# A change to a kernel

A Trainium2 kernel in raw Bass. Each change is traced through the code before it is run; then its result is given, and at the end why.

## The inputs

From the reference program:

~~~python
D_MODEL = 2048
BATCH = 1
SEQ = 256
DEPTH = 1
DEC_BATCH = 8
DEC_SEQ = 1
PAST_LEN = 2048
PAGE_SIZE = 128
D_CONV = D_MODEL // 2
CONV_W = 3
N_HEADS = 8
DK = D_MODEL // 32
DV = 2 * DK
QK_W = N_HEADS * 2 * DK
V_W = N_HEADS * DV
ROT_DIM = DK // 4
ROPE_THETA = 500000.0
N_MEM = 256
MEM_HEADS = 4
MEM_HD = D_MODEL // 8
CROSS_W = MEM_HEADS * MEM_HD
N_BRANCH = 3
N_KEYS = 128
N_EXPERTS = N_KEYS * N_KEYS
PEER_HEADS = 8
PEER_TOPK = 16
D_KEY = 256
Q_BLOCK = 128
PEER_BLOCK = 128
EPS = 1e-6
NEG_INF = -1e30
IN_WIDTHS = (D_CONV, D_CONV, D_CONV, QK_W, QK_W, V_W, CROSS_W, N_BRANCH * D_MODEL)
IN_COLS = sum(IN_WIDTHS)
SPLIT_POINTS = tuple(int(s) for s in np.cumsum(IN_WIDTHS)[:-1])
kernel_name = "hybrid_conv_diffattn_mem_peer_step"
~~~

The reference program's inputs, by name, type and shape:

~~~text
x_prompt: float32 [1, 256, 2048]
x_sample: float32 [8, 1, 2048]
mem_prompt: float32 [1, 256, 2048]
cache_k: float32 [1, 160, 128, 8, 128]
cache_v: float32 [1, 160, 128, 8, 128]
page_table: int32 [8, 16]
state_conv: float32 [1, 8, 2, 1024]
cache_mem_k: float32 [1, 8, 256, 4, 256]
cache_mem_v: float32 [1, 8, 256, 4, 256]
norm1_w: float32 [1, 2048]
w_in: float32 [1, 2048, 13312]
conv_w: float32 [1, 3, 1024]
q_norm_w: float32 [1, 64]
k_norm_w: float32 [1, 64]
lambda_q1: float32 [1, 64]
lambda_k1: float32 [1, 64]
lambda_q2: float32 [1, 64]
lambda_k2: float32 [1, 64]
subln_w: float32 [1, 128]
mem_norm_w: float32 [1, 2048]
w_mem_kv: float32 [1, 2048, 2048]
mq_norm_w: float32 [1, 256]
mk_norm_w: float32 [1, 256]
w_conv_out: float32 [1, 1024, 2048]
w_diff_out: float32 [1, 1024, 2048]
w_cross_out: float32 [1, 1024, 2048]
w_o: float32 [1, 2048, 2048]
norm2_w: float32 [1, 2048]
w_peer_q: float32 [1, 2048, 2048]
sub_keys: float32 [1, 2, 128, 128]
peer_u: float32 [1, 16384, 2048]
peer_v: float32 [1, 16384, 2048]
~~~

## The kernel

This version passes the check below. Parts that the changes do not touch are left out, as marked.

~~~python
from contextlib import ExitStack, contextmanager
import numpy as np
import concourse.bass as bass
from concourse import mybir
F32 = mybir.dt.float32
I32 = mybir.dt.int32
U32 = mybir.dt.uint32
ALU = mybir.AluOpType
ACT = mybir.ActivationFunctionType
X = mybir.AxisListType.X
ds = bass.ds
P = 128
D = 2048
KC = D // P
TP, TS = 256, 8
NT = TP + TS
DC = D // 2
BC = DC // P
HEADS, DK, DV = 8, 64, 128
# ... lines 20 to 22 left out
NKEY, PH, TOPK = 128, 8, 16
# ... lines 24 to 26 left out
BLK = 256
NR = 2
# ... lines 29 to 31 left out
        self.eng, self.sem, self.base, self.k = eng, sem, 0, 0
    def run(self, ins):
        ins.then_inc(self.sem, 1)
        self.k += 1
    def settle(self):
        self.eng.wait_ge(self.sem, self.base + self.k)
# ... lines 38 to 43 left out
    def loop(self, n, per):
        base, k = self.base, self.k
        with self.eng.Fori(0, n) as i:
            self.base, self.k = base + (i * per + k), 0
            yield i
            assert self.k == per, f"the body has {self.k} steps, not {per}"
        self.base, self.k = base, k + n * per
def build(nc, A, O):
# ... lines 52 to 62 left out
    peer_u, peer_v = A["peer_u"][0], A["peer_v"][0]
# ... lines 64 to 67 left out
    with ctx:
        def sb(name, shape, dt=F32):
            return ctx.enter_context(nc.sbuf_tensor("sb_" + name, shape, dt))
        def sem(name):
            return ctx.enter_context(nc.semaphore(name))
        ps = ctx.enter_context(nc.psum_tensor("ps", [P, 8, 512], F32))
        wring = sb("wring", [P, NR, KC, BLK])
        bregion = sb("bregion", [P, 4096])
# ... lines 76 to 79 left out
        mkv = sb("mkv", [P, 2, 2 * DC])
        S = sb("S", [P, TS, PAGES, 2 * HEADS])
# ... lines 82 to 87 left out
        oflat = oreg[:, :, :].rearrange("p a b -> p (a b)")
# ... lines 89 to 91 left out
        cflat = conv[:, :, :].rearrange("p a b -> p (a b)")
        PART = 8
        temp = [ring4[:, :, :].rearrange("p a b -> p (a b)"), bregion[:, :]]
        x_rows, h2_rows = rows[:, :, 0:D], rows[:, :, D:2 * D]
        cs_rows = Ad[:, :, :, :].rearrange("p a b c -> p (a b c)")
        n2_w, sk_rows = mkv[:, 0, :], mkv[:, 1, 0:2 * P].rearrange("p (c d) -> p c d", c=2)
        skT = mkv[:, 1, 2 * P:4 * P].rearrange("p (c d) -> p c d", c=2)
        sq_mkv = mkv[:, :, :].rearrange("p a b -> p (a b)")
        kpages = [ring4[:, n, :] for n in range(4)] + [sq_mkv[:, n * DC:(n + 1) * DC] for n in range(4)]
        ring_flat = ring4[:, :, :].rearrange("p a b -> p (a b)")
        scores = cflat[:, 0:3 * 2 * PH * NKEY].rearrange("p (t n) -> p t n", t=3)
        work = S[:, :, :, :].rearrange("p a b c -> p (a b c)")
        colrows, lam4 = work[0:72, 0:P], work[:, P:P + 4 * DK].rearrange("p (a n) -> p a n", a=4)
        mask = work[:, 0:2 * TP].rearrange("p (t n) -> p t n", t=2)
        sg = work[:, 1024:1024 + 2 * NT].rearrange("p (s n) -> p s n", s=2)
# ... lines 107 to 139 stand in the diff
        PV = 2 + PAGES - DP
        weighed = work[:, 0:DC]
        own_heads = [sq_mkv[0:n, o:o + DC] for n, o in ((MH, 2 * DC), (HEADS, 3 * DC))]
        ident = sb("ident", [P, P])
# ... lines 144 to 151 left out
        stat = sb("stat", [P, 64])
# ... lines 153 to 157 left out
        Ad_f, Sm_f = cs_rows, Sm[:, :, :, :].rearrange("p a b c -> p (a b c)")
        tmpm = small[:, 0:3, :].rearrange("p a b -> p (a b)")[:, 0:NT]
        names = """consts x_in x_clear mem_in cols_in st_in small_in lam_in rope_in pt_in x_ss x_scaled xT_full xT_taken
            cols_full cols_ready st_full chunk_full chunk_taken tr_full rows_taken kprod_ready
            scores_clear q_ready qk_stored q_scratch kpage_used token_done conv_ready cs_full cs_rows
            conv_stored sqrt_in sqrt_out mk_ready mkv_stored self_full self_in max_full max_diag mb_full
            exp_in exp_out sum_in sum_full a_ready attn_staged tt_full qk_T s_full sm_ready exp_ready
# ... lines 165 to 170 stand in the diff
        s = {n: sem(n) for n in names}
        w_landed = [sem(f"w_landed{i}") for i in range(NR)]
        bw_landed = [sem(f"bw_landed{i}") for i in range(NR)]
        k_landed = [sem(f"k_landed{i}") for i in range(8)]
# ... lines 175 to 185 stand in the diff
        def _(sp):
            sp.dma_start(colrows[0:16, :], A["norm1_w"][0].rearrange("(k p) -> k p", p=P)).then_inc(s["cols_in"], 16)
            sp.dma_start(colrows[16:32, :], A["mem_norm_w"][0].rearrange("(k p) -> k p", p=P)).then_inc(s["cols_in"], 16)
            sp.dma_start(colrows[32:56, :], A["conv_w"][0].rearrange("w (k p) -> (w k) p", p=P)).then_inc(s["cols_in"], 16)
            sp.dma_start(colrows[56:72, :], A["norm2_w"][0].rearrange("(k p) -> k p", p=P)).then_inc(s["cols_in"], 16)
            sp.dma_start(x_rows[:, 0:2, :], A["x_prompt"][0].rearrange("(t p) d -> p t d", p=P)).then_inc(s["x_in"], 16)
            sp.dma_start(x_rows[0:TS, 2, :], A["x_sample"].rearrange("b t d -> (b t) d")).then_inc(s["x_in"], 16)
            def fetch(r, src, col):
                sp.dma_start(wring[:, r], src[:, :, ds(col, BLK)]).then_inc(w_landed[r], 16)
            def stream(n, src, col, c0, before):
                for r in range(NR):
                    if before:
                        sp.wait_ge(s[before[0]], before[1] - 2 * (NR - 1 - r))
                    fetch(r, src, col + r * BLK)
                with sp.Fori(0, n // NR - 1) as i:
                    for r in range(NR):
                        sp.wait_ge(s["chunk_full"], i * (2 * NR) + (c0 + 2 * r + 2))
# ... lines 203 to 206 left out
            def gate_weights(b, n, r, i=0):
                sp.wait_ge(s["y_full"], i * (2 * NR) + (16 * b + 2 * n - 2))
                fetch(r, w_in, i * (NR * BLK) + (gate_col[b] + n * BLK))
            def branch_weights(b, n, r, i=0):
                sp.dma_start(bwring[:, r], w_br[b][:, :, ds(i * (NR * BLK) + n * BLK, BLK)]).then_inc(bw_landed[r], 16)
            for b in range(3):
                if b == 0:
                    for r in range(NR):
                        sp.wait_ge(s["chunk_full"], C_O - 2 * (NR - 1 - r))
                        fetch(r, w_in, gate_col[b] + r * BLK)
                    sp.wait_ge(s["chunk_full"], C_O)
# ... lines 218 to 224 left out
                    sp.wait_ge(s["attn_done"], 2)
# ... lines 226 to 230 left out
                else:
                    for r in range(NR):
                        gate_weights(b, r, r)
                        branch_weights(b, r, r)
                    with sp.Fori(0, 8 // NR - 1) as i:
                        for r in range(NR):
                            gate_weights(b, NR + r, r, i)
# ... lines 238 to 248 stand in the diff
            st = Steps(pool, s["pool_done"])
# ... lines 250 to 257 stand in the diff
            st_rows = ring4[0:2 * TS, 0, :]
            pool.dma_start(st_rows, A["state_conv"][0].rearrange("b t c -> (b t) c")).then_inc(s["st_in"], 16)
            for dst, name in ((qn_w, "q_norm_w"), (kn_w, "k_norm_w"), (mq_w, "mq_norm_w"), (mk_w, "mk_norm_w")):
                pool.dma_start(dst[:, :], A[name][0:1, :].to_broadcast([P, dst.shape[1]])).then_inc(s["small_in"], 16)
# ... lines 262 to 264 left out
            pool.dma_start(h2_rows[:, 0:2, :], A["mem_prompt"][0].rearrange("(t p) d -> p t d", p=P)).then_inc(s["mem_in"], 16)
            pool.dma_start(rope[:, :, :], rope_tab).then_inc(s["rope_in"], 16)
            st(nc.gpsimd.memset(ident[:, :], 0.0))
# ... lines 268 to 277 left out
            def load_pages(i, g):
                par, half = g // 4 % 2, g % 2
                if g % 4 == 0:
                    b = i * 2 + g // 4
                    pool.wait_ge(s["token_done"], i * 2 + (g // 4 + 1))
                    pool.dma_start(qb[:, par, :], q_dram[ds(b, 1), :].to_broadcast([P, DC])).then_inc(qb_landed[par], 16)
# ... lines 284 to 288 left out
            def multiply_pages(i, g):
                par, half = g // 4, g % 2
# ... lines 291 to 354 left out
            pool.dma_start(x_rows[:, 0:2, :], A["x_prompt"][0].rearrange("(t p) d -> p t d", p=P)).then_inc(s["x_again"], 16)
            pool.dma_start(x_rows[0:TS, 2, :], A["x_sample"].rearrange("b t d -> (b t) d")).then_inc(s["x_again"], 16)
            st(nc.gpsimd.iota(iota_i, pattern=[[1, TOPK]], base=0, channel_multiplier=0))
# ... lines 358 to 361 left out
            pool.dma_start(n2_w, A["norm2_w"][0:1, :].to_broadcast([P, D])).then_inc(s["n2_in"], 16)
            pool.dma_start(sk_rows, A["sub_keys"][0].rearrange("c k d -> k c d")).then_inc(s["sk_in"], 16)
            pool.wait_ge(s["h2_ready"], 1)
            pool.dma_start(h2_dram, h2_rows[0:TS, 2, :]).then_inc(s["h2_scratch"], 16)
# ... lines 366 to 407 stand in the diff
            mm = nc.tensor.matmul
            pe.wait_ge(s["consts"], 1)
            pe.wait_ge(s["cols_in"], 64)
            nc.tensor.transpose(ps[:, 0, 0:72], colrows, ident[0:72, 0:72]).then_inc(s["cols_full"], 1)
            pe.wait_ge(s["st_in"], 16)
            for j in range(BC):
                last = nc.tensor.transpose(ps[:, 1, j * 16:(j + 1) * 16], ring4[0:16, 0, j * P:(j + 1) * P], ident[0:16, 0:16])
            last.then_inc(s["st_full"], 1)
            def transpose_rows(src, k, bank, tiles):
                for t, (first, n) in enumerate(tiles):
                    last = nc.tensor.transpose(ps[:, bank, first:first + n], src[0:n, t, k * P:(k + 1) * P], ident[0:n, 0:n])
                return last
            pe.wait_ge(s["x_scaled"], 1)
            for k in range(KC):
                if k >= 4:
                    pe.wait_ge(s["xT_taken"], k - 3)
                transpose_rows(x_rows, k, 4 + k % 4, TILES).then_inc(s["xT_full"], 1)
            pe.wait_ge(s["xT_taken"], KC)
            def chunk(r, c, n, rhs):
                pe.wait_ge(s["chunk_taken"], n + 1)
                for k in range(KC):
                    last = mm(ps[:, (2 * r + c) % 4, 0:NT], wring[:, r, k, c * P:(c + 1) * P], rhs[:, k, :], start=(k == 0), stop=(k == KC - 1))
                last.then_inc(s["chunk_full"], 1)
            def linear(g0, n_blocks, c0, rhs, turn=None):
                with pe.Fori(0, n_blocks // NR) as i:
                    for r in range(NR):
                        pe.wait_ge(w_landed[r], i * 16 + 16 * (g0 // NR + 1))
# ... lines 435 to 441 left out
            def turner(c0, m0):
                def turn(q, m):
                    pe.wait_ge(s["chunk_taken"], m + (c0 + 4 + 1))
                    pe.wait_ge(s["rows_taken"], m + (m0 + 1))
                    for t, (first, n) in enumerate(TILES):
                        last = nc.tensor.transpose(ps[0:n, 4 + q % 2, t * P:(t + 1) * P], zst[:, q % 2, first:first + n], ident[:, :])
# ... lines 448 to 458 left out
            def conv_state():
                pe.wait_ge(s["conv_ready"], 1)
                pe.wait_ge(s["rows_taken"], 32 + 2)
                for j in range(BC):
                    last = nc.tensor.transpose(ps[0:2 + TS, 4 + j // 4, (j % 4) * P:(j % 4 + 1) * P], conv[:, BC + j, TP - 2:NT], ident[:, :])
# ... lines 464 to 522 left out
            def attention(n_heads, base, w):
# ... lines 524 to 526 left out
                with pe.Fori(0, n_heads // 2) as i:
# ... lines 528 to 536 left out
                    for u in range(2):
                        pe.wait_ge(s["qk_T"], i * 2 + (base + u + 1))
                        T = temp[u][:, 6 * w:6 * w + 1024]
# ... lines 540 to 588 left out
            def columns(i, k, kind):
# ... lines 590 to 592 left out
                for h in range(BC):
                    last = mm(ps[:, 3, ds(i * (4 * BC) + ((1 - kind) * 64 + k * BC + h), 1)], src[:, h * P:(h + 1) * P], ones[0:n, 0:1], start=True, stop=True)
# ... lines 595 to 630 left out
            for k in range(KC):
                if k >= 4:
                    pe.wait_ge(s["h2T_taken"], k - 3)
                transpose_rows(x_rows, k, 4 + k % 4, TILES).then_inc(s["h2T_full"], 1)
            pe.wait_ge(s["h2T_taken"], KC)
            pe.wait_ge(s["sk_in"], 16)
            for c in range(2):
                last = nc.tensor.transpose(ps[:, 6, c * P:(c + 1) * P], sk_rows[:, c, :], ident[:, :])
            last.then_inc(s["sk_full"], 1)
            pe.wait_ge(s["sk_ready"], 1)
            def score(q, m):
                pe.wait_ge(s["chunk_taken"], m + (C_PQ + 4 + 1))
                pe.wait_ge(s["rows_taken"], m + (R_PQ + 1))
                for t, (first, n) in enumerate(TILES):
                    last = mm(ps[0:n, 4 + q % 2, t * P:(t + 1) * P], zst[:, q % 2, first:first + n], skT[:, q % 2, :], start=True, stop=True)
                last.then_inc(s["tr_full"], 1)
            linear(G_PQ, 8, C_PQ, hT, score)
            pe.wait_ge(s["rows_taken"], 64 + 2)
            pe.wait_ge(s["chunk_taken"], 104 + 4)
            pe.wait_ge(s["zero_ready"], 1)
            def add_zero(t, start, stop):
                n = TILES[t][1]
                for q in range(4):
# ... lines 654 to 687 stand in the diff
            A_ = nc.scalar.activation
            act.sem_inc(s["chunk_taken"], 4)
            act.sem_inc(s["gate_done"], 2)
            junk = cflat[:, 0:D]
            def square_sums(tiles):
                for col, src, n in tiles:
                    st(A_(junk[0:n], src, ACT.Square, accum_out=stat[0:n, col:col + 1]))
            def root(n, ap):
                act.wait_ge(s["sqrt_in"], n)
                st(A_(ap, ap, ACT.Sqrt))
# ... lines 698 to 722 left out
            def to_rows(n_chunks, c0, m0, out, col):
                act.wait_ge(s["rows_taken"], m0 + 2)
                with st.loop(n_chunks // 4, 12) as i:
                    for q in range(4):
# ... lines 727 to 730 left out
                        at = ds(i * (4 * P) + (col + q * P), P)
                        st.run(A_(out[:, 0:2, at], ps[:, 4 + q % 2, 0:2 * P].rearrange("p (t n) -> p t n", t=2), ACT.Copy))
                        st(A_(out[0:TS, 2, at], ps[0:TS, 4 + q % 2, 2 * P:3 * P], ACT.Copy))
                        act.sem_inc(s["rows_taken"], 1)
# ... lines 735 to 778 left out
            def attention(n_heads, base, w, srcs, out, n_rows, scale):
                T0 = 6 * w
                tt = 512 * (w // P)
                with st.loop(n_heads // 2, 2 * (3 + 1 + n_rows + 1 + 1)) as i:
# ... lines 783 to 792 left out
                    for u in range(2):
                        act.wait_ge(s["sm_ready"], i * 2 + (base + u + 1))
                        for n in range(n_rows):
                            dst = temp[u][:, T0 + tt + n * 256:T0 + tt + (n + 1) * 256]
                            src = dst if n_rows == 4 else flat(u)[:, tt + n * 256:tt + (n + 1) * 256]
                            st.run(A_(dst, src, ACT.Exp, scale=scale, bias=stat[:, 16 * u + 4 + n:16 * u + 5 + n],
                                      accum_out=stat[:, 16 * u + 8 + n:16 * u + 9 + n]))
# ... lines 800 to 834 left out
            for k in range(KC):
                act.wait_ge(s["h2T_full"], k + 1)
                st(A_(hT[:, k, :], ps[:, 4 + k % 4, 0:NT], ACT.Copy, scale=cols[:, 56 + k:57 + k]))
                act.sem_inc(s["h2T_taken"], 1)
            act.wait_ge(s["x1_rows"], 1)
            square_sums([(t, x_rows[0:n, t, :], n) for t, (_, n) in enumerate(TILES)])
            act.sem_inc(s["n2_ss"], 1)
# ... lines 842 to 871 stand in the diff
            V = nc.vector
            TT, TSC, STT, CP, RED, REC = V.tensor_tensor, V.tensor_scalar, V.scalar_tensor_tensor, V.tensor_copy, V.tensor_reduce, V.reciprocal
            def signal(name, n=1):
                dve.sem_inc(s[name], n)
# ... lines 876 to 878 left out
            signal("rows_taken", 2)
# ... lines 880 to 913 left out
            def rows_from(n_chunks, m0, out, add=False):
                with st.loop(n_chunks // 4, 8) as i:
                    for q in range(4):
                        dve.wait_ge(s["tr_full"], i * 4 + (m0 + q + 1))
                        at = ds(i * (4 * P) + q * P, P)
                        src = ps[:, 4 + q % 2, 0:2 * P].rearrange("p (t n) -> p t n", t=2)
                        own = ps[0:TS, 4 + q % 2, 2 * P:3 * P]
# ... lines 921 to 1215 left out
            def merge(b, first, n):
                with st.loop(n // 4, 8) as i:
                    for q in range(4):
                        dve.wait_ge(s["gate_done"], i * 4 + (16 * b + first + q + 3))
                        dve.wait_ge(s["y_full"], i * 4 + (16 * b + first + q + 1))
                        at = ds(i * (4 * NT) + (BC + first + q) * NT, NT)
# ... lines 1222 to 1262 left out
            def best16(rows_of):
                for values, _, src, _ in rows_of:
                    st.run(V.max(values[:, 0:8], src))
                st.settle()
                for values, places, src, rest in rows_of:
                    st.run(V.max_index(places[:, 0:8], values[:, 0:8], src))
                    st.run(V.match_replace(rest, values[:, 0:8], src, -3e38))
                st.settle()
                for values, _, _, rest in rows_of:
                    st.run(V.max(values[:, 8:16], rest))
                st.settle()
# ... lines 1274 to 1384 stand in the diff
         ("conv_sample", (1, 8, 2, 1024))]
def rope_table():
    half = DK // 8
    freq = np.float32(500000.0) ** (-np.arange(half, dtype=np.float32) / np.float32(half))
# ... lines 1389 to 1391 left out
    return np.ascontiguousarray(tab.reshape(3, P, 2 * half).transpose(1, 0, 2))
def kernel(**inputs):
# ... lines 1394 to 1396 left out
    arrays, A, O = {}, {}, {}
    for name, a in list(inputs.items()) + [("rope_tab", rope_table())]:
        a = np.ascontiguousarray(a)
        arrays[f"in_{name}_dram"] = a
        A[name] = nc.dram_tensor(f"in_{name}_dram", a.shape, mybir.dt.from_np(a.dtype), kind="ExternalInput").ap()
    for name, shape in _OUTS:
        O[name] = nc.dram_tensor(f"out_{name}_dram", shape, F32, kind="ExternalOutput").ap()
# ... lines 1404 to 1406 left out
~~~

## The check

Each version is built for the chip and then run in the instruction-level simulator with its race detector on. The run must end, and the outputs must be finite and agree with the reference within bounds. A version can fail by a data race, a semaphore race, a deadlock, NaN or inf, wrong values, a read of memory that it has not written, or a refusal by the build. The simulator fills memory that was never written with NaN and refuses most reads of bytes that still belong to an earlier tile.

## Change 1, to the kernel above

~~~diff
--- before.py
+++ after.py
@@ -107,33 +107,33 @@
         rt = ring4[:, :, :].rearrange("p a b -> p (a b)")
         top_v, top_i = [mkv[:, 1, n:n + 3 * 256].rearrange("p (t n) -> p t n", t=3) for n in (4 * P, 4 * P + 3 * 256)]
         top_i = top_i.bitcast(U32)
-        top_f = rt[:, 0:256]
+        top_f, part_f, pick = rt[:, 0:32], rt[:, 32:64], rt[:, 64:96]
+        part_i = rt[:, 96:112].bitcast(U32)
+        shifted = rt[:, 112:240]
         win_v, win_p = [rt[:, n:n + 3 * P].rearrange("p (t n) -> p t n", t=3) for n in (256, 640)]
         win_p = win_p.bitcast(U32)
-        part_i, part_f = rt[:, 1024:1152].bitcast(U32), rt[:, 1152:1408]
-        pick = rt[:, 1408:1664]
         iota_i, iota_f = rt[:, 1664:1680].bitcast(I32), rt[:, 1680:1696]
         idx_f = rt[:, 1696:1824]
         idx_all = rt[:, 1824:2208].bitcast(I32).rearrange("p (t n) -> p t n", t=3)
         idx_flat = rt[:, 1824:2208].bitcast(I32)
         gates = rt[:, 2208:2592].rearrange("p (t n) -> p t n", t=3)
-        uidx = rt[:, 2824:2824 + 3 * TOPK].bitcast(I32).rearrange("p (s n) -> p s n", s=3)
+        uidx = rt[:, 2824:2824 + 4 * TOPK].bitcast(I32).rearrange("p (s n) -> p s n", s=4)
         sidx, sgate = rt[:, 2624:2632].bitcast(I32), rt[:, 2632:2640]
-        act_a = rt[:, 2640:2672].rearrange("p (s n) -> p s n", s=2)
-        act_g = rt[:, 2672:2704].rearrange("p (s n) -> p s n", s=2)
-        wexp = rt[:, 2704:2736].rearrange("p (s n) -> p s n", s=2)
+        act_a, act_g, wexp = [rt[:, n:n + 4 * TOPK].rearrange("p (s n) -> p s n", s=4) for n in (1024, 1088, 1152)]
+        own_a, own_g = rt[:, 1216:1224], rt[:, 1224:1232]
+        own_shifted = rt[:, 1232:1360]
         wz = rt[:, 2736:2800].rearrange("p (b c) -> p b c", b=TS)
         denom = rt[:, 2800:2824]
         diag = rt[:, 3072:3584].rearrange("p (s n) -> p s n", s=4)
         zero512 = rt[:, 3584:4096]
-        hot = oflat[:, 2048:4096]
-        cand, cand_rest = [oflat[:, n:n + 3 * 256].rearrange("p (t n) -> p t n", t=3) for n in (0, 768)]
-        score_rest = work[:, 0:3 * NKEY].rearrange("p (t n) -> p t n", t=3)
-        shifted = oflat[:, 1536:1536 + 3 * P]
-        u_slots = [wring[:, r].rearrange("p k n -> p (k n)")[:, h * D:(h + 1) * D] for r in range(NR) for h in range(2)]
+        score_rest = cs_rows[:, 0:2 * NKEY].rearrange("p (c n) -> p c n", c=2)
+        cand, cand_rest, hot = [cs_rows[:, n:n + 256] for n in (256, 512, 768)]
+        UR, ER = 4, 8
+        w_slots = [wring[:, r].rearrange("p k n -> p (k n)")[:, h * D:(h + 1) * D] for r in range(NR) for h in range(2)]
         hflat = hT[:, :, :].rearrange("p k n -> p (k n)")
-        e_slots = [bregion[:, 0:D], bregion[:, D:2 * D], hflat[:, 0:D], hflat[:, D:2 * D]]
-        hb = [oflat[:, 0:D], oflat[:, D:2 * D]]
+        u_slots = [bregion[:, 0:D], bregion[:, D:2 * D], mkv[:, 0, :], work]
+        e_slots = w_slots + [hflat[:, 0:D], hflat[:, D:2 * D], oflat[:, 0:D], oflat[:, D:2 * D]]
+        hb = [cflat[:, 0:D], cflat[:, 2 * D:3 * D]]
         VR, DR = 4, 2
         v_slots = [rows[:, t, c * DC:(c + 1) * DC] for t in range(2) for c in range(3)]
         DP = 6
@@ -165,6 +165,7 @@
             p_ready at_full at_ready o_full attn_done vpage_used vo_ready sub_in sub_full sub_scaled
             gate_full gate_done y_full y_taken merge_ready x_again h2_ready h2T_full h2T_taken h2_scratch
             sk_in sk_full sk_ready gate_in gate_out idx_ready sT_full sT_in u_used a_in a_out w_ready
+            own_idx_ready own_gate_in own_gate_out own_a_in own_a_out own_w_ready
             diag_ready v_used yo_full y_ready y_stored hb_used zero_ready dve_done act_done pool_done
             n2_in lam_pre lam_exp x1_rows n2_ss sums_free weights_staged dpage_used weighed_ready
             weighed_used sums_masked columns_done sub_taken gather_turn loop_turn""".split()
@@ -175,11 +176,18 @@
         v_landed = [sem(f"v_landed{i}") for i in range(VR + DR)]
         qb_landed = [sem(f"qb_landed{i}") for i in range(2)]
         u_landed = [sem(f"u_landed{i}") for i in range(4)]
-        e_landed = [sem(f"e_landed{i}") for i in range(4)]
+        e_landed = [sem(f"e_landed{i}") for i in range(ER)]
         hb_landed = [sem(f"hb_landed{i}") for i in range(2)]
         G_QKV, G_CONV, G_MEM, G_GATE, G_O, G_PQ = 0, 16, 28, 36, 60, 68
         C_QKV, C_CONV, C_MEM, C_O, C_PQ = 0, 32, 56, 72, 88
         R_QKV, R_O, R_PQ = 0, 32, 48
+        SLOTS = 2 * PH * TOPK + TS
+        OWN, OWN_ROUTED = 14, 9
+        OWN0 = OWN * TOPK
+        def first_slot(g):
+            return g * TOPK + (TS if g >= OWN else 0)
+        def v_before(n):
+            return 0 if n < 2 * TOPK else (n - 2 * TOPK + 1) * (SLOTS - 20) // (SLOTS - 2 * TOPK)
         selfA = small[:, 4, 64:128].rearrange("p (h b) -> p h b", h=HEADS)
         block = ctx.enter_context(nc.Block())
         @block.sync
@@ -238,11 +246,12 @@
                             branch_weights(b, NR + r, r, i)
             stream(8, w_o, 0, C_O, ("y_full", 48))
             stream(8, w_pq, 0, C_PQ, ("chunk_full", C_PQ))
-            for t in range(2):
-                sp.wait_ge(s["y_ready"], t + 1)
-                sp.dma_start(O["y_prompt"][0, t * P:(t + 1) * P, :], x_rows[:, t, :]).then_inc(s["y_stored"], 16)
+            sp.wait_ge(s["y_ready"], 1)
+            sp.dma_start(O["y_prompt"][0, 0:P, :], x_rows[:, 0, :]).then_inc(s["y_stored"], 16)
+            sp.wait_ge(s["y_ready"], 2)
+            sp.dma_start(O["y_sample"].rearrange("b t d -> (b t) d"), x_rows[0:TS, 2, :]).then_inc(s["y_stored"], 16)
             sp.wait_ge(s["y_ready"], 3)
-            sp.dma_start(O["y_sample"].rearrange("b t d -> (b t) d"), x_rows[0:TS, 2, :]).then_inc(s["y_stored"], 16)
+            sp.dma_start(O["y_prompt"][0, P:2 * P, :], x_rows[:, 1, :]).then_inc(s["y_stored"], 16)
             sp.wait_ge(s["y_stored"], 48)
         @block.gpsimd
         def _(pool):
@@ -250,8 +259,8 @@
             pool.sem_inc(s["kpage_used"], 8)
             pool.sem_inc(s["vpage_used"], VR)
             pool.sem_inc(s["dpage_used"], DR)
-            pool.sem_inc(s["u_used"], 4)
-            pool.sem_inc(s["v_used"], 4)
+            pool.sem_inc(s["u_used"], UR)
+            pool.sem_inc(s["v_used"], ER)
             pool.sem_inc(s["hb_used"], 2)
             pool.sem_inc(s["token_done"], 2)
             pool.dma_start(pt[:, :], A["page_table"].rearrange("(a b) n -> a (b n)", a=1)).then_inc(s["pt_in"], 16)
@@ -366,42 +375,41 @@
             def gather(table, dst, idx, landed):
                 pool.sem_inc(s["gather_turn"], 1)
                 nc.gpsimd.indirect_dma_start(dst, None, table, bass.IndirectOffsetOnAxis(ap=idx, axis=0)).then_inc(landed, 16)
-            def gather_u(k, g, j):
-                pool.wait_ge(s["u_used"], g * TOPK + (j + 1))
-                gather(peer_u, u_slots[j % 4], uidx[:, k, j:j + 1], u_landed[j % 4])
-            def gather_v(k, g, j):
-                pool.wait_ge(s["v_used"], g * TOPK + (j + 1))
-                gather(peer_v, e_slots[j % 4], uidx[:, k, j:j + 1], e_landed[j % 4])
-            def heads(i, k):
-                st(nc.gpsimd.tensor_copy(uidx[:, (k + 1) % 3, :], idx_flat[:, ds(i * (3 * TOPK) + (k + 1) * TOPK, TOPK)]))
-                for j in range(TOPK):
-                    gather_u((k + 1) % 3, i * 3 + (k + 1), j)
-                    gather_v(k, i * 3 + k, j)
-            pool.wait_ge(s["idx_ready"], 1)
-            st(nc.gpsimd.tensor_copy(uidx[:, 0, :], idx_flat[:, 0:TOPK]))
-            for j in range(TOPK):
-                gather_u(0, 0, j)
-            pool.wait_ge(s["idx_ready"], 2)
-            with st.loop(2, 3) as i:
-                for k in range(3):
-                    heads(i, k)
-            pool.wait_ge(s["idx_ready"], 3)
-            with st.loop(3, 3) as i:
-                for k in range(3):
-                    heads(i + 2, k)
-            pool.wait_ge(s["idx_ready"], 4)
-            pool.wait_ge(s["h2_scratch"], 16)
-            for j in range(TOPK):
-                gather_v(0, 15, j)
-                if j % 2:
-                    b = j // 2
+            def gather_u(n, idx):
+                pool.wait_ge(s["u_used"], n + 1)
+                gather(peer_u, u_slots[n % UR], idx, u_landed[n % UR])
+            def gather_v(n, idx):
+                pool.wait_ge(s["v_used"], n + 1)
+                gather(peer_v, e_slots[n % ER], idx, e_landed[n % ER])
+            def expert_rows(n):
+                if OWN0 <= n < OWN0 + TS:
+                    return sidx[:, n - OWN0:n - OWN0 + 1]
+                m = n if n < OWN0 else n - TS
+                return uidx[:, m // TOPK % 4, m % TOPK:m % TOPK + 1]
+            v = 0
+            for n in range(SLOTS):
+                own = OWN0 <= n < OWN0 + TS
+                m = n if n < OWN0 else n - TS
+                if own:
+                    b = n - OWN0
+                    if b == 0:
+                        pool.wait_ge(s["own_idx_ready"], 1)
+                        pool.wait_ge(s["h2_scratch"], 16)
                     pool.wait_ge(s["hb_used"], b + 1)
                     pool.dma_start(hb[b % 2], h2_dram[b:b + 1, :].to_broadcast([P, D])).then_inc(hb_landed[b % 2], 16)
-                    pool.wait_ge(s["u_used"], 2 * P + b + 1)
-                    gather(peer_u, u_slots[b % 4], sidx[:, b:b + 1], u_landed[b % 4])
-            for b in range(TS):
-                pool.wait_ge(s["v_used"], 2 * P + b + 1)
-                gather(peer_v, e_slots[b % 4], sidx[:, b:b + 1], e_landed[b % 4])
+                elif m % TOPK == 0:
+                    g = m // TOPK
+                    pool.wait_ge(s["idx_ready"], g + 1)
+                    st(nc.gpsimd.tensor_copy(uidx[:, g % 4, :], idx_flat[:, g * TOPK:(g + 1) * TOPK]))
+                gather_u(n, expert_rows(n))
+                while v < v_before(n):
+                    if v == 0:
+                        pool.wait_ge(s["chunk_full"], C_PQ + 16)
+                    gather_v(v, expert_rows(v))
+                    v += 1
+            while v < SLOTS:
+                gather_v(v, expert_rows(v))
+                v += 1
             pool.wait_ge(s["qk_stored"], 64)
         @block.tensor
         def _(pe):
@@ -654,34 +662,33 @@
                     last = mm(ps[0:n, 4 * (t % 2) + q, :], zero512[:, 0:n], zero512, start=start, stop=stop, skip_group_check=True)
                 return last
             def add_heads(g0, n):
-                bank = 4 * (g0 // PH)
+                bank, v0 = 4 * (g0 // PH), first_slot(g0)
                 with pe.Fori(0, n) as g:
                     for j in range(TOPK):
                         pe.wait_ge(s["diag_ready"], g * TOPK + (g0 * TOPK + j + 1))
-                        pe.wait_ge(e_landed[j % 4], g * 64 + 16 * (g0 * 4 + j // 4 + 1))
+                        pe.wait_ge(e_landed[(v0 + j) % ER], g * (16 * TOPK // ER) + 16 * ((v0 + j) // ER + 1))
                         for q in range(4):
-                            last = mm(ps[:, bank + q, :], diag[:, j % 4, :], e_slots[j % 4][:, q * 512:(q + 1) * 512], start=False, stop=False, skip_group_check=True)
+                            last = mm(ps[:, bank + q, :], diag[:, j % 4, :], e_slots[(v0 + j) % ER][:, q * 512:(q + 1) * 512], start=False, stop=False, skip_group_check=True)
                         last.then_inc(s["v_used"], 1)
             add_zero(0, True, False)
-            add_heads(0, 7)
+            add_heads(0, PH)
+            add_zero(0, False, True).then_inc(s["yo_full"], 1)
+            add_zero(1, True, False)
+            add_heads(PH, 3)
             pe.wait_ge(s["sT_in"], 1)
-            nc.tensor.transpose(ps[:, 4, 0:TS], idx_f[0:TS, :], ident[0:TS, 0:TS])
-            nc.tensor.transpose(ps[:, 4, TS:2 * TS], gates[0:TS, 2, :], ident[0:TS, 0:TS]).then_inc(s["sT_full"], 1)
-            add_heads(7, 1)
-            add_zero(0, False, True).then_inc(s["yo_full"], 1)
-            pe.wait_ge(s["idx_ready"], 4)
-            add_zero(1, True, False)
-            add_heads(8, 8)
-            add_zero(1, False, True).then_inc(s["yo_full"], 1)
-            pe.wait_ge(s["y_ready"], 1)
+            nc.tensor.transpose(ps[:, 0, 0:TS], idx_f[0:TS, :], ident[0:TS, 0:TS])
+            nc.tensor.transpose(ps[:, 0, TS:2 * TS], gates[0:TS, 2, :], ident[0:TS, 0:TS]).then_inc(s["sT_full"], 1)
+            add_heads(PH + 3, OWN - PH - 3)
+            pe.wait_ge(s["own_w_ready"], 1)
             add_zero(2, True, False)
-            pe.wait_ge(s["w_ready"], 17)
             for b in range(TS):
-                pe.wait_ge(e_landed[b % 4], 16 * (64 + b // 4 + 1))
+                pe.wait_ge(e_landed[(OWN0 + b) % ER], 16 * ((OWN0 + b) // ER + 1))
                 for q in range(4):
-                    last = mm(ps[0:TS, q, :], wz[:, b, :], e_slots[b % 4][:, q * 512:(q + 1) * 512], start=False, stop=False, skip_group_check=True)
+                    last = mm(ps[0:TS, q, :], wz[:, b, :], e_slots[(OWN0 + b) % ER][:, q * 512:(q + 1) * 512], start=False, stop=False, skip_group_check=True)
                 last.then_inc(s["v_used"], 1)
             add_zero(2, False, True).then_inc(s["yo_full"], 1)
+            add_heads(OWN, 2 * PH - OWN)
+            add_zero(1, False, True).then_inc(s["yo_full"], 1)
         @block.scalar
         def _(act):
             st = Steps(act, s["act_done"])
@@ -842,30 +849,54 @@
             root(7, stat[:, 0:3])
             act.wait_ge(s["scores_clear"], 1)
             to_rows(16, C_PQ, R_PQ, scores, 0)
-            act.wait_ge(s["gate_in"], 1)
-            def winners(t):
-                st(A_(win_v[:, t, :], shifted[:, t * P:(t + 1) * P], ACT.Exp, scale=stat[:, t:t + 1]))
-            def diagonals(g0, n):
-                with st.loop(n, 1 + TOPK) as g:
-                    act.wait_ge(s["a_in"], g + (g0 + 1))
-                    st(A_(act_g[:, 0, :], act_a[:, 0, :], ACT.Gelu))
-                    act.sem_inc(s["a_out"], 1)
-                    act.wait_ge(s["w_ready"], g + (g0 + 1))
-                    for j in range(TOPK):
-                        act.wait_ge(s["v_used"], g * TOPK + (g0 * TOPK + j + 1))
-                        st(A_(diag[:, j % 4, :], ident[:, :], ACT.Copy, scale=wexp[:, 0, j:j + 1]))
-                        act.sem_inc(s["diag_ready"], 1)
+            def activations(g):
+                act.wait_ge(s["a_in"], g + 1)
+                st(A_(act_g[:, g % 4, :], act_a[:, g % 4, :], ACT.Gelu))
+                act.sem_inc(s["a_out"], 1)
+            def winners(g):
+                t, at = g // PH, slice(g % PH * TOPK, (g % PH + 1) * TOPK)
+                act.wait_ge(s["gate_in"], g + 1)
+                st(A_(win_v[:, t, at], shifted[:, at], ACT.Exp, scale=stat[:, t:t + 1]))
+                act.sem_inc(s["gate_out"], 1)
+            def own_winners():
+                act.wait_ge(s["own_gate_in"], 1)
+                st(A_(win_v[:, 2, :], own_shifted, ACT.Exp, scale=stat[:, 2:3]))
+                act.sem_inc(s["own_gate_out"], 1)
+            def own_activations():
+                act.wait_ge(s["own_a_in"], 1)
+                st(A_(own_g, own_a, ACT.Gelu))
+                act.sem_inc(s["own_a_out"], 1)
+            def diagonal(g, j):
+                k = g * TOPK + j
+                if j == 0:
+                    act.wait_ge(s["w_ready"], g + 1)
+                if k >= 4:
+                    g4, j4 = (k - 4) // TOPK, (k - 4) % TOPK
+                    act.wait_ge(s["v_used"], ER + first_slot(g4) + j4 + 1)
+                st(A_(diag[:, k % 4, :], ident[:, :], ACT.Copy, scale=wexp[:, g % 4, j:j + 1]))
+                act.sem_inc(s["diag_ready"], 1)
             winners(0)
-            winners(1)
-            act.sem_inc(s["gate_out"], 1)
-            diagonals(0, 4)
-            act.wait_ge(s["gate_in"], 2)
-            winners(2)
-            act.sem_inc(s["gate_out"], 1)
-            diagonals(4, 12)
-            act.wait_ge(s["a_in"], 2 * PH + 1)
-            st(A_(act_g[:, 0, 0:TS], act_a[:, 0, 0:TS], ACT.Gelu))
-            act.sem_inc(s["a_out"], 1)
+            v = 0
+            for n in range(SLOTS):
+                for k in range(v, v_before(n)):
+                    if not OWN0 <= k < OWN0 + TS:
+                        m = k if k < OWN0 else k - TS
+                        diagonal(m // TOPK, m % TOPK)
+                v = v_before(n)
+                m = n if n < OWN0 else n - TS
+                if n == OWN0 + TS - 1:
+                    own_activations()
+                elif not OWN0 <= n < OWN0 + TS and m % TOPK == TOPK - 1:
+                    g = m // TOPK
+                    activations(g)
+                    if g + 1 < 2 * PH:
+                        winners(g + 1)
+                    if g == OWN_ROUTED:
+                        own_winners()
+            for k in range(v, SLOTS):
+                m = k if k < OWN0 else k - TS
+                if not OWN0 <= k < OWN0 + TS:
+                    diagonal(m // TOPK, m % TOPK)
         @block.vector
         def _(dve):
             st = Steps(dve, s["dve_done"])
@@ -1274,111 +1305,112 @@
                 for values, places, _, rest in rows_of:
                     st.run(V.max_index(places[:, 8:16], values[:, 8:16], rest))
                 st.settle()
-            def half_best(t, m, area):
-                at, a = slice(m * NKEY, (m + 1) * NKEY), slice(m * TOPK, (m + 1) * TOPK)
-                return top_v[:, t, a], top_i[:, t, a], scores[:, t, at], score_rest[:, area, :]
-            def head_best(tiles, h):
+            def route(t, h):
+                if t == 0:
+                    dve.wait_ge(s["rows_taken"], R_PQ + 2 + 2 * h + 2)
+                else:
+                    dve.wait_ge(s["rows_taken"], R_PQ + 2 + 2 * PH)
+                halves = []
+                for c in range(2):
+                    m = 2 * h + c
+                    a = slice(m * TOPK, (m + 1) * TOPK)
+                    halves.append((top_v[:, t, a], top_i[:, t, a], scores[:, t, m * NKEY:(m + 1) * NKEY], score_rest[:, c, :]))
+                best16(halves)
                 a = 2 * h * TOPK
-                for t in tiles:
-                    v1, v2 = top_v[:, t, a:a + TOPK], top_v[:, t, a + TOPK:a + 2 * TOPK]
-                    st.run(TT(cand[:, t, :].rearrange("p (a b) -> p a b", a=TOPK), v1.unsqueeze(2).broadcast_to([P, TOPK, TOPK]),
-                              v2.unsqueeze(1).broadcast_to([P, TOPK, TOPK]), ALU.add))
-                st.settle()
-                a = slice(h * TOPK, (h + 1) * TOPK)
-                best16([(win_v[:, t, a], win_p[:, t, a], cand[:, t, :], cand_rest[:, t, :]) for t in tiles])
-            def experts(t, h0=0, nh=PH):
-                four, n = [P, nh, TOPK, TOPK], nh * TOPK
-                at = slice(h0 * TOPK, h0 * TOPK + n)
-                st(CP(top_f[:, 0:2 * n], top_i[:, t, 2 * h0 * TOPK:2 * h0 * TOPK + 2 * n]))
-                hf = top_f[:, 0:2 * n].rearrange("p (h c n) -> p h c n", h=nh, c=2)
-                hot_n = hot[:, 0:n * TOPK]
-                f4 = lambda ap: ap.rearrange("p (h a b) -> p h a b", h=nh, a=TOPK)
+                v1, v2 = top_v[:, t, a:a + TOPK], top_v[:, t, a + TOPK:a + 2 * TOPK]
+                st(TT(cand.rearrange("p (a b) -> p a b", a=TOPK), v1.unsqueeze(2).broadcast_to([P, TOPK, TOPK]),
+                      v2.unsqueeze(1).broadcast_to([P, TOPK, TOPK]), ALU.add))
+                at = slice(h * TOPK, (h + 1) * TOPK)
+                best16([(win_v[:, t, at], win_p[:, t, at], cand, cand_rest)])
+                square = [P, TOPK, TOPK]
+                hot3 = hot.rearrange("p (a b) -> p a b", a=TOPK)
+                st.run(CP(top_f, top_i[:, t, a:a + 2 * TOPK]))
                 for half, (op, arg) in enumerate(((ALU.logical_shift_right, 4), (ALU.bitwise_and, 15))):
-                    part = part_f[:, half * P:half * P + n]
-                    st(V.tensor_single_scalar(part_i[:, 0:n], win_p[:, t, at], arg, op))
-                    st(CP(part, part_i[:, 0:n]))
-                    pf = part.rearrange("p (h n) -> p h n", h=nh).unsqueeze(3).broadcast_to(four)
-                    st(TT(f4(hot_n), pf, iota_f.unsqueeze(1).unsqueeze(1).broadcast_to(four), ALU.is_equal))
-                    st(TT(f4(hot_n), f4(hot_n), hf[:, :, half, :].unsqueeze(2).broadcast_to(four), ALU.mult))
-                    st(RED(pick[:, half * P:half * P + n], hot_n.rearrange("p (a b) -> p a b", b=TOPK), X, ALU.add))
-                st(STT(idx_f[:, at], pick[:, 0:n], float(NKEY), pick[:, P:P + n], ALU.mult, ALU.add))
+                    part, found = [ap[:, half * TOPK:(half + 1) * TOPK] for ap in (part_f, pick)]
+                    st(V.tensor_single_scalar(part_i, win_p[:, t, at], arg, op))
+                    st(CP(part, part_i))
+                    st(TT(hot3, part.unsqueeze(2).broadcast_to(square), iota_f.unsqueeze(1).broadcast_to(square), ALU.is_equal))
+                    st(TT(hot3, hot3, top_f[:, half * TOPK:(half + 1) * TOPK].unsqueeze(1).broadcast_to(square), ALU.mult))
+                    st(RED(found, hot3, X, ALU.add))
+                st(STT(idx_f[:, at], pick[:, 0:TOPK], float(NKEY), pick[:, TOPK:2 * TOPK], ALU.mult, ALU.add))
                 st(CP(idx_all[:, t, at], idx_f[:, at]))
-            for m in range(2 * PH):
-                dve.wait_ge(s["rows_taken"], R_PQ + 2 + m + 1)
-                if m == 2 * PH - 1:
-                    signal("idx_ready")
-                best16([half_best(t, m, t) for t in range(2)])
-                if m % 2:
-                    head_best((0, 1), m // 2)
-                if m == PH + 1:
-                    experts(0, 0, PH // 2)
-            def shift_winners(t0, n):
-                wv = win_v[:, t0:t0 + n, :].rearrange("p t (h n) -> p (t h) n", n=TOPK)
-                st(TT(shifted[:, t0 * P:(t0 + n) * P].rearrange("p (g n) -> p g n", n=TOPK), wv, wv[:, :, 0:1].broadcast_to([P, n * PH, TOPK]), ALU.subtract))
+            def route_next(g):
+                t, h = g // PH, g % PH
+                route(t, h)
+                signal("idx_ready")
+                at = slice(h * TOPK, (h + 1) * TOPK)
+                if t:
+                    dve.wait_ge(s["gate_out"], g - PH + 1)
+                st(TT(shifted[:, at], win_v[:, t, at], win_v[:, t, h * TOPK:h * TOPK + 1].broadcast_to([P, TOPK]), ALU.subtract))
                 signal("gate_in")
-            def softmax_gates(t0, n, n_out):
-                wv = win_v[:, t0:t0 + n, :].rearrange("p t (h n) -> p (t h) n", n=TOPK)
-                sums = denom[:, 0:n * PH]
-                dve.wait_ge(s["gate_out"], n_out)
+            def shift_own():
+                wv = win_v[:, 2, :].rearrange("p (h n) -> p h n", n=TOPK)
+                st(TT(own_shifted.rearrange("p (h n) -> p h n", n=TOPK), wv, wv[:, :, 0:1].broadcast_to([P, PH, TOPK]), ALU.subtract))
+                signal("own_gate_in")
+            def own_gates():
+                dve.wait_ge(s["own_gate_out"], 1)
+                wv = win_v[:, 2, :].rearrange("p (h n) -> p h n", n=TOPK)
+                sums = denom[:, 0:PH]
                 st(RED(sums, wv, X, ALU.add))
                 st(REC(sums, sums))
-                st(TT(gates[:, t0:t0 + n, :].rearrange("p t (h n) -> p (t h) n", n=TOPK), wv, sums.unsqueeze(2).broadcast_to([P, n * PH, TOPK]), ALU.mult))
-            shift_winners(0, 2)
-            experts(0, PH // 2, PH // 2)
-            signal("idx_ready")
-            softmax_gates(0, 2, 1)
-            def dot(h2, slot, out):
-                st(V.tensor_tensor_reduce(out=work, in0=u_slots[slot], in1=h2, scale=1.0, scalar=0.0, op0=ALU.mult, op1=ALU.add, accum_out=out))
+                st(TT(gates[:, 2, :].rearrange("p (h n) -> p h n", n=TOPK), wv, sums.unsqueeze(2).broadcast_to([P, PH, TOPK]), ALU.mult))
+                signal("sT_in")
+            def weigh(g):
+                t, at = g // PH, slice(g % PH * TOPK, (g % PH + 1) * TOPK)
+                dve.wait_ge(s["gate_out"], g + 1)
+                total = denom[:, 8:9]
+                st(RED(total, win_v[:, t, at], X, ALU.add))
+                st(REC(total, total))
+                dve.wait_ge(s["a_out"], g + 1)
+                if g >= 4:
+                    dve.wait_ge(s["diag_ready"], (g - 3) * TOPK)
+                st(STT(wexp[:, g % 4, :], win_v[:, t, at], total, act_g[:, g % 4, :], ALU.mult, ALU.mult))
+                signal("w_ready")
+            def dot(n, h2, out):
+                dve.wait_ge(u_landed[n % UR], 16 * (n // UR + 1))
+                st(V.tensor_tensor_reduce(out=u_slots[n % UR], in0=u_slots[n % UR], in1=h2, scale=1.0, scalar=0.0, op0=ALU.mult, op1=ALU.add, accum_out=out))
                 signal("u_used")
-            def dot_heads(g0, n):
-                t = g0 // PH
-                with st.loop(n, TOPK + 1) as g:
-                    for j in range(TOPK):
-                        dve.wait_ge(u_landed[j % 4], g * 64 + 16 * (g0 * 4 + j // 4 + 1))
-                        dot(h2_rows[:, t, :], j % 4, act_a[:, 0, j:j + 1])
-                    signal("a_in")
-                    dve.wait_ge(s["a_out"], g + (g0 + 1))
-                    dve.wait_ge(s["v_used"], g * TOPK + (g0 * TOPK + 4))
-                    st(TT(wexp[:, 0, :], act_g[:, 0, :], gates[:, t, ds(g * TOPK + g0 % PH * TOPK, TOPK)], ALU.mult))
-                    signal("w_ready")
-            def add_output(t):
+            def add_output(t, k):
                 n = TILES[t][1]
                 y = x_rows[0:n, t, :].rearrange("p (a b) -> p a b", a=4)
-                dve.wait_ge(s["yo_full"], t + 1)
+                dve.wait_ge(s["yo_full"], k)
                 st(TT(y, ps[0:n, 4 * (t % 2):4 * (t % 2) + 4, :], y, ALU.add))
                 signal("y_ready")
-            for g in range(PH // 2):
-                dot_heads(g, 1)
-                for h in (2 * g, 2 * g + 1):
-                    best16([half_best(2, 2 * h + c, c) for c in range(2)])
-                    head_best((2,), h)
-            shift_winners(2, 1)
-            dot_heads(4, 1)
-            experts(1)
-            signal("idx_ready")
-            dot_heads(5, 1)
-            experts(2)
-            softmax_gates(2, 1, 2)
-            signal("sT_in")
-            dot_heads(6, 2)
-            dve.wait_ge(s["sT_full"], 1)
-            st.run(CP(sidx, ps[:, 4, 0:TS]))
-            st(CP(sgate, ps[:, 4, TS:2 * TS]))
-            signal("idx_ready")
-            dot_heads(8, 1)
-            add_output(0)
-            dot_heads(9, 7)
-            for b in range(TS):
-                dve.wait_ge(hb_landed[b % 2], 16 * (b // 2 + 1))
-                dve.wait_ge(u_landed[b % 4], 16 * (64 + b // 4 + 1))
-                dot(hb[b % 2], b % 4, act_a[:, 0, b:b + 1])
-                signal("hb_used")
-            signal("a_in")
-            add_output(1)
-            dve.wait_ge(s["a_out"], 2 * PH + 1)
-            st(TT(wz.rearrange("p b c -> p (b c)")[:, 0:TS * TS:TS + 1], act_g[:, 0, 0:TS], sgate, ALU.mult))
-            signal("w_ready")
-            add_output(2)
+            route_next(0)
+            for g in range(2 * PH):
+                if g == OWN:
+                    for b in range(TS):
+                        dve.wait_ge(hb_landed[b % 2], 16 * (b // 2 + 1))
+                        dot(OWN0 + b, hb[b % 2], own_a[:, b:b + 1])
+                        signal("hb_used")
+                    signal("own_a_in")
+                for j in range(TOPK):
+                    dot(first_slot(g) + j, h2_rows[:, g // PH, :], act_a[:, g % 4, j:j + 1])
+                    if j == 3 and g + 1 < 2 * PH:
+                        route_next(g + 1)
+                    if j == 6 and g >= 1:
+                        weigh(g - 1)
+                    if j == 12 and 2 <= g < 2 + PH:
+                        route(2, g - 2)
+                        if g == 2 + PH - 1:
+                            shift_own()
+                    if j == 12 and g == 2 + PH:
+                        own_gates()
+                    if j == 9 and g == PH + 2:
+                        add_output(0, 1)
+                    if j == 14 and g == 12:
+                        dve.wait_ge(s["sT_full"], 1)
+                        st.run(CP(sidx, ps[:, 0, 0:TS]))
+                        st(CP(sgate, ps[:, 0, TS:2 * TS]))
+                        signal("own_idx_ready")
+                    if j == 9 and g == OWN:
+                        dve.wait_ge(s["own_a_out"], 1)
+                        st(TT(wz.rearrange("p b c -> p (b c)")[:, 0:TS * TS:TS + 1], own_g, sgate, ALU.mult))
+                        signal("own_w_ready")
+                signal("a_in")
+            weigh(2 * PH - 1)
+            add_output(2, 2)
+            add_output(1, 3)
 _OUTS = [("y_prompt", (1, 256, 2048)), ("y_sample", (8, 1, 2048)), ("k_prompt", (1, 1, 256, 8, 128)),
          ("v_prompt", (1, 1, 256, 8, 128)), ("conv_prompt", (1, 1, 2, 1024)), ("mem_k_prompt", (1, 1, 256, 4, 256)),
          ("mem_v_prompt", (1, 1, 256, 4, 256)), ("k_sample", (1, 8, 1, 8, 128)), ("v_sample", (1, 8, 1, 8, 128)),
~~~

### Trace

1. The diff, in order.
 - Views: `top_f`, `part_f`, `pick`, `part_i` and `shifted` shrink to one head. `act_a`, `act_g`, `wexp` become rings of 4, `uidx` a ring of 4. `cand`, `cand_rest`, `hot`, `score_rest` move to `cs_rows`. `u_slots` become bregion, `mkv[:, 0, :]` and `work`; `e_slots` are 8 (wring, hT, oflat). `hb` moves to cflat.
 - Six `own_*` semaphores are added, and `e_landed` becomes 8. Helpers `first_slot` and `v_before` appear; SLOTS=264, OWN0=224.
 - SP stores y in the order tile 0, sample, tile 1.
 - Pool primes 4 and 8, and one unrolled gather stream replaces the loops.
 - PE: head groups 0-7, 8-10, 11-13, own tokens, 14-15. The own transposes move to bank 0 and the waits on `idx_ready` 4 and `y_ready` 1 go.
 - ACT: per-head winners, activations, diagonals.
 - DVE: `route`, `weigh`, `dot` interleaved per slot.

2. Views in rt. 0:240 holds top_f to shifted, 256:1024 win_v and win_p, 1024:1216 the three rings, 1216:1360 the own buffers, 1664:1824 iota and idx_f, 2824:2888 uidx, 3072 onward diag. Nothing overlaps. `hb` lies on scores tiles 0 and 2: tile 2 is last read by `route(2, 7)` at g=9, and Pool loads hb after `own_idx_ready` at g=12. Tile 1 scores are untouched. Closed.

3. Do gathers hit bytes PQ still reads? u gathers start at `idx_ready` 1, while PQ may still run. They touch bregion, n2_w and work; skT and top_v sit in `mkv[:, 1]`. The v gathers first wait `chunk_full, C_PQ + 16` = 104, after the last PQ matmul has read wring and hT. The printed lines show no collision; zst's allocation is left out.

4. uidx reuse. At head 4 (n=64), v_before(63) = 32*244//232 = 33, so v 32 was issued, which waited for slot 24 consumed; head 0 is finished. At head 13 (n=208), v=185 with slot 176 consumed against head 9 ending at 159. At head 14 (n=232), v=210 with 201 consumed against head 10 ending at 175. Closed.

5. Landing counts. `g * 32 + 16 * ((v0 + j) // 8 + 1)` fits, since 16 slots put two gathers on each of 8 semaphores; first_slot(14)=232=29*8. Gather n+8 waits for n to be consumed, so no landed semaphore has two DMAs in flight, the case the Trainium skill's DMA page warns of. Closed.

6. Deadlock at the own tokens? v=216 needs slot 208 consumed, which needs `weigh(13)`, at head 14 j=6, slot 238. v_before(237)=216 and v_before(238)=217, so Pool issues u 238 before v 216. DVE reaches j=6 with `a_out` 14 given at ACT's n=223. ACT blocks on `diagonal(13, 0)` at n=230 before `own_activations`, yet `own_a_out` is wanted only at j=9, after that weigh. Own v=232 is met at n=253, later than slot 241. The cycle does not form.

7. PSUM. `add_output(0, 1)` at g=10 j=9 precedes `sT_in` (j=12), so bank 0 is read before the transposes write it. The copies to sidx and sgate precede `own_w_ready`, which guards `add_zero(2, True, False)`. Banks 4-7 stay open without another start there. Closed.

8. Rings of 4. `weigh(g)` waits `diag_ready, (g - 3) * TOPK`; a diagonal waits for slot k-4 through `v_used`; shifted waits `gate_out, g - PH + 1`. In-place `dot` frees its slot after its st. Closed.

9. Which tile's numbers does idx_f hold when PE transposes it? PE runs `nc.tensor.transpose(ps[:, 0, 0:TS], idx_f[0:TS, :], ...)` and expects tile 2. But `st(STT(idx_f[:, at], ...` writes columns h*16 to h*16+15 for whatever t `route` was given; only idx_all has a tile index. Tile 2's head h is routed at g=h+2, j=12. Tile 1's head h is routed by `route_next(h+8)` at g=h+7, j=3, which is later.
 Head 0: tile 2 at g=2, tile 1 at g=7. Head 3: tile 2 at g=5, tile 1 at g=10 j=3. `sT_in` comes at g=10 j=12, so columns 0:64 already carry tile 1's experts.

10. What orders the remaining writes against the read? DVE waits for `sT_full` only at g=12, j=14. Between lie `route_next(12)` at g=11 j=3 (columns 64:80) and `route_next(13)` at g=12 j=3 (columns 80:96).
 PE transposes after heads 8-10, last slot 175. That needs `weigh(10)`, at g=11 j=6, so the write of columns 64:80 falls before the read.
 Slot 175 is gathered when v_before(n) reaches 176: 167*244//232=175, 168*244//232=176, hence n=199. u gather 199 waits `u_used` 200, that is 4 primes and 196 dots, through slot 195 = head 12 j=3. That dot signals `u_used` before `route_next(13)` begins. From then PE's chain (Pool, v gather, diag 175, matmul, transpose) runs beside DVE's STT into `idx_f[:, 80:96]`.

11. Could ACT close this? Diagonal m=175 is emitted in step n=199, after `activations(11)` and `winners(12)`. Those need `a_in` 12 and `gate_in` 13, both given by the end of head 11, before `route_next(13)`. DVE waits inside `route_next(13)` are `rows_taken` and, after the write, `gate_out` 6. Nothing makes the write wait for PE or PE wait for the write. The read of `idx_f[0:TS, :]` and the write of columns 80:96 are unordered.

12. The transposed `gates[0:TS, 2, :]` has its tile index and is sound. The sample tokens would anyway get tile 1 experts for at least heads 0-4 beside tile 2 gates, so y_sample would also be wrong in value. The race comes earlier, during the run at head 12, and holds whatever the timing, because no semaphore joins the two accesses. The forecast is a data race on idx_f between DVE and PE, with wrong values behind it.

Verdict before the run: it fails with a data race (chance of passing: 4 in 100).

### Result

The version failed with a data race.

~~~text
RaceCondition: Single-core race (core 0)
READ(sb_ring4) without proper synchronization with prior op WRITE(sb_ring4) which is DVE instruction #2082, but this READ is only synchronized with DVE instructions through #2054.
Prior Instruction I-15251 : DVE TensorScalarPtr wait:S[dve_done]>=1885 out=[dt.float32@sb_ring4_set+1776:[[4096, 128], [1, 16]]] in=[dt.float32@sb_ring4_set+64:[[4096, 128], [1, 16]], 128, dt.float32@sb_ring4_set+80:[[4096, 128], [1, 16]]] op0=AluOpType.mult reverse0=False op1=AluOpType.add reverse1=False apply_transpose=False is_tensor_scalar_addr=False is_scalar_tensor_tensor=True is_tensor_tensor_scan=False negate_second_output=False  update:S[dve_done]++1
Current Instruction I-7887 :  PE Matmult wait:S[sT_in]>=1 out=[dt.float32@ps_set:[[4096, 128], [1, 8]]] in=[dt.float32@sb_ident_set:[[128, 8], [1, 8]], dt.float32@sb_ring4_set+1696:[[4096, 8], [1, 128]]] start_tensor_calc=True stop_tensor_calc=True is_transpose=True tile_size=(32, 128) tile_position=(0, 0) 
~~~

## Trying a fix

Steps 9 to 11 found it. The PE read at `sb_ring4_set+1696` after `sT_in` is `idx_f`; DVE #2082 writes 1776, columns 80:96 from `route_next(13)`, beyond the synchronised #2054. Tile 2 needs its own index row; an added wait would leave step 9's wrong experts.

~~~diff
--- before.py
+++ after.py
@@ -114,5 +114,5 @@
         win_p = win_p.bitcast(U32)
         iota_i, iota_f = rt[:, 1664:1680].bitcast(I32), rt[:, 1680:1696]
-        idx_f = rt[:, 1696:1824]
+        idx_f, own_idx_f = rt[:, 1696:1824], rt[:, 1408:1536]
         idx_all = rt[:, 1824:2208].bitcast(I32).rearrange("p (t n) -> p t n", t=3)
         idx_flat = rt[:, 1824:2208].bitcast(I32)
@@ -677,5 +677,5 @@
             add_heads(PH, 3)
             pe.wait_ge(s["sT_in"], 1)
-            nc.tensor.transpose(ps[:, 0, 0:TS], idx_f[0:TS, :], ident[0:TS, 0:TS])
+            nc.tensor.transpose(ps[:, 0, 0:TS], own_idx_f[0:TS, :], ident[0:TS, 0:TS])
             nc.tensor.transpose(ps[:, 0, TS:2 * TS], gates[0:TS, 2, :], ident[0:TS, 0:TS]).then_inc(s["sT_full"], 1)
             add_heads(PH + 3, OWN - PH - 3)
@@ -1333,6 +1333,7 @@
                     st(TT(hot3, hot3, top_f[:, half * TOPK:(half + 1) * TOPK].unsqueeze(1).broadcast_to(square), ALU.mult))
                     st(RED(found, hot3, X, ALU.add))
-                st(STT(idx_f[:, at], pick[:, 0:TOPK], float(NKEY), pick[:, TOPK:2 * TOPK], ALU.mult, ALU.add))
-                st(CP(idx_all[:, t, at], idx_f[:, at]))
+                found_idx = (own_idx_f if t == 2 else idx_f)[:, at]
+                st(STT(found_idx, pick[:, 0:TOPK], float(NKEY), pick[:, TOPK:2 * TOPK], ALU.mult, ALU.add))
+                st(CP(idx_all[:, t, at], found_idx))
             def route_next(g):
                 t, h = g // PH, g % PH
~~~

Tile 2's eight heads fill all 128 columns of `own_idx_f` before `sT_in`, and nothing writes it afterwards, so the transpose reads stable and correct experts. Columns 1408:1536 held the old `pick` and are free among the printed views. Instruction and semaphore counts stay the same. The remaining risk is a fault behind the race, in the own-token tail at heads 14 and 15 or in a left-out view; recounting slots 224 to 263 shows no cycle. Chance of passing: 87 in 100.

The patched version passed the check.

The pass confirms that the race on `idx_f` is gone, that the check finds no second fault behind it, and that y_sample agrees; the patched version was not run on a chip. The patch cures the fault. It adds no wait and keeps the interleaving of the change, and gives up only 128 columns of `rt` per partition. Giving `idx_f` itself a tile index would do as well, but it takes 384 columns, and the largest gap among the printed views of `rt` has 304 (1360:1664).

## Why change 1 failed

The rule comes from the message: a read must be synchronized with the prior write. A scratch buffer without a tile index also has to hold the right tile's numbers when it is read. Before the change `experts(2)` was the last writer of `idx_f` before `sT_in`, and none followed, so one buffer served all three tiles.

A chip would be harmed too (not run): the engines run in parallel unless semaphores join them, as the Trainium skill's architecture page says. By the code alone, tile 1 has already overwritten heads 0 to 4 on every schedule.

The trace in hindsight. Steps 9 to 11 decided it, and the run bears them out. Recounting holds: `v_before(198)` is 175 and `v_before(199)` is 176, and u gather 199 needs 196 dots, through slot 195.

Step 6 has one false label, "own v=232": own slots are 224 to 231, and 232 is head 14's first, whose gather waits for own slot 224. Its n=253 is right for 232. Own v=224 is met at n=245, still later than slot 241, so the conclusion stands. Step 1 is also wrong about `shifted`: `rt[:, 112:240]` has 128 columns, which is one tile of eight heads and not one head; no later step rests on that.

The wrong values of step 12 follow from the code but were never shown by a run, since the race stopped the failing version first; `own_idx_f` in the patched version removes them. The pass settles the deadlock doubt in the simulator only. Step 3 left zst's unprinted allocation open.

To carry over. When a change interleaves per-tile work that used to run tile after tile, check each scratch buffer without a tile index: a later reader needs the last write before it to be its own tile's, and if it runs on another engine, its read must also be ordered before the next tile's write, by a wait or by a chain of waits.
